# A change to a kernel

A Trainium2 kernel in Tile. Each change is traced through the code before it is run; then its result is given, and at the end why.

## The inputs

From the reference program:

~~~python
D_MODEL = 1024
BATCH = 1
SEQ = 256
DEPTH = 2
N_EVEN = (DEPTH + 1) // 2
N_ODD = DEPTH // 2
NSA_HEADS = 8
NSA_KV_HEADS = 2
NSA_GROUP = NSA_HEADS // NSA_KV_HEADS
NSA_HEAD_DIM = 64
CMP_BLOCK = 32
CMP_STRIDE = 16
SLC_BLOCK = 64
SLC_TOP_N = 16
SLC_LOCAL = 2
WINDOW = 512
Q_BLOCK = 128
FORCED_SCORE = 1e6
GDN_HEADS = 4
GDN_HEAD_DIM = 128
GDN_CONV = 4
GDN_CHUNK = 64
POOL_SIZES = (2, 4, 8, 16)
POOL_GROUP = D_MODEL // 4
D_FF = 2816
N_EXPERTS = 8
TOP_K = 2
D_FF_EXPERT = 3584
ROPE_THETA = 10000.0
LN_EPS = 1e-5
NORM_EPS = 1e-6
DN_ALPHA = (2 * DEPTH) ** 0.25
DN_BETA = (8 * DEPTH) ** -0.25
NSA_Q = NSA_HEADS * NSA_HEAD_DIM
NSA_KV = NSA_KV_HEADS * NSA_HEAD_DIM
NSA_GATES = 3 * NSA_HEADS
GDN_W = GDN_HEADS * GDN_HEAD_DIM
IN_SPLITS = (NSA_Q,) + (NSA_KV,) * 6 + (NSA_GATES,) + (GDN_W,) * 4 + (GDN_HEADS, GDN_HEADS)
D_IN = sum(IN_SPLITS)
D_MIX = NSA_Q + GDN_W
kernel_name = "hybrid_nsa_gdn_pool_moe"
F32 = jnp.float32
~~~

The reference program's inputs, by name, type and shape:

~~~text
x: float32 [1, 256, 1024]
ev_w_in: float32 [1, 1024, 3360]
ev_cmp_pe_k: float32 [1, 32, 64]
ev_cmp_w_k: float32 [1, 32, 64, 64]
ev_cmp_pe_v: float32 [1, 32, 64]
ev_cmp_w_v: float32 [1, 32, 64, 64]
ev_conv_w: float32 [1, 4, 1536]
ev_a_log: float32 [1, 4]
ev_dt_bias: float32 [1, 4]
ev_gdn_norm: float32 [1, 128]
ev_w_out: float32 [1, 1024, 1024]
ev_ln1_g: float32 [1, 1024]
ev_ln1_b: float32 [1, 1024]
ev_ffn_wg: float32 [1, 1024, 2816]
ev_ffn_wu: float32 [1, 1024, 2816]
ev_ffn_wd: float32 [1, 2816, 1024]
ev_ln2_g: float32 [1, 1024]
ev_ln2_b: float32 [1, 1024]
od_pool_w: float32 [1, 4, 256, 256]
od_pool_scale: float32 [1, 1024]
od_ln1_g: float32 [1, 1024]
od_ln1_b: float32 [1, 1024]
od_router_w: float32 [1, 1024, 8]
od_exp_wg: float32 [1, 8, 1024, 3584]
od_exp_wu: float32 [1, 8, 1024, 3584]
od_exp_wd: float32 [1, 8, 3584, 1024]
od_ln2_g: float32 [1, 1024]
od_ln2_b: float32 [1, 1024]
~~~

## The kernel

This version passes the check below. Parts that the changes do not touch are left out, as marked.

~~~python
import math
from contextlib import ExitStack, contextmanager
from types import SimpleNamespace
import numpy as np
import concourse.bass as bass
import concourse.tile as tile
from concourse import mybir
from concourse._compat import with_exitstack
F32 = mybir.dt.float32
F32R = mybir.dt.float32r
I32 = mybir.dt.int32
BF16 = mybir.dt.bfloat16
AF = mybir.ActivationFunctionType
OP = mybir.AluOpType
AX = mybir.AxisListType
PSUM = bass.MemoryType.PSUM
P = 128
S = 256
TT = S // P
D = 1024
KT = D // P
NH, NKV, HD = 8, 2, 64
NCMP, CSTRIDE = 15, 16
GH = 4
CH = 64
DFF = 2816
NE = 8
DFE = 3584
ALPHA = 4.0 ** 0.25
LN_EPS = 1e-5
NORM_EPS = 1e-6
RSQRT_SEED = 0x5F3759DF - (1 << 22) - (1 << 31)
BIG = 1e30
POOL_SIZES = (2, 4, 8, 16)
STG = 2048
HALF = STG // 2
FIRST = 600000
C = 96
ROUNDS = -(-S // C)
def _constants():
# ... lines 41 to 43 left out
    same = (col // CH) == (row // CH)
# ... lines 45 to 51 left out
    def table(pos):
        ang = (pos.astype(np.float32)[:, None] * inv[None, :]).astype(np.float32).astype(np.float64)
        c, s = np.cos(ang), np.sin(ang)
        return np.concatenate([c, c], 1), np.concatenate([-s, s], 1)
# ... lines 56 to 74 left out
    for b in (2, 4, 8, 16, 32):
        m = np.arange(HD) // b
        lv.append(((col // (2 * b)) == m[None, :]) & ((col // b) % 2 == 1))
    parts["lx"] = np.concatenate(lv, 1) * 1.0
    offs, mats, o = {}, [], 0
    for k, v in parts.items():
        offs[k] = (o, v.shape[1])
        o += v.shape[1]
        mats.append(np.broadcast_to(v, (P, v.shape[1])))
    consts = np.ascontiguousarray(np.concatenate(mats, 1).astype(np.float32))
    t = np.arange(S)
# ... lines 86 to 92 left out
CONSTS, OFFS, BANDS = _constants()
@with_exitstack
def hybrid_kernel(ctx, tc, consts, bands, x, ev_w_in, ev_cmp_pe_k, ev_cmp_w_k, ev_cmp_pe_v, ev_cmp_w_v, ev_conv_w,
                  ev_a_log, ev_dt_bias, ev_gdn_norm, ev_w_out, ev_ln1_g, ev_ln1_b, ev_ffn_wg, ev_ffn_wu,
                  ev_ffn_wd, ev_ln2_g, ev_ln2_b, od_pool_w, od_pool_scale, od_ln1_g, od_ln1_b, od_router_w,
                  od_exp_wg, od_exp_wu, od_exp_wd, od_ln2_g, od_ln2_b, out):
    nc = tc.nc
    V, A, T, DMA = nc.vector, nc.scalar, nc.tensor, nc.sync
    persist = ctx.enter_context(tc.tile_pool(name="persist", bufs=1))
    wpool = ctx.enter_context(tc.tile_pool(name="wpool", bufs=4))
    stage_a = ctx.enter_context(tc.tile_pool(name="stage_a", bufs=4))
    ps_tp = ctx.enter_context(tc.tile_pool(name="ps_tp", bufs=2, space=PSUM))
    gone = [0]
    @contextmanager
    def urgent(offset):
        with tc.high_priority(offset - gone[0]):
            first = tc.cur_priority
            yield
            gone[0] += tc.cur_priority - first
    stages = [(stage_a, 4)]
    ring = []
    def stage_tile():
        if not ring:
            for pool, n in stages:
                ring.extend([pool] * n)
        return ring.pop(0).tile([P, STG], F32, name="stg", tag="stg")
    def halves(t, b):
        return r3(t[:, :HALF], b), r3(t[:, HALF:], b)
    def bank(name, pool=None):
        return (pool or ps_mm).tile([P, 512], F32, name=name, tag="bank")
    def r3(ap, b):
        return ap.rearrange("p (a b) -> p a b", b=b)
    def wchunk(loads, b, after=None):
        st = stage_tile()
        width = sum(n for _, n in loads)
        o = 0
        a = None
        for src, n in loads:
            assert src.shape[0] == P
            k = src.shape[1]
            assert n == src.shape[2]
            a = k
            DMA.dma_start(out=r3(st[:, :k * b], b)[:, :, o:o + n], in_=src)
            o += n
        assert o == b
        parts = []
        step = max(1, a // 2) if a * b > HALF else a
        for a0 in range(0, a, step):
            n = step * b
            wh = wpool.tile([P, HALF], F32R, name="wh", tag="wh")
            wl = wpool.tile([P, HALF], F32R, name="wl", tag="wl", bufs=4)
            src = st[:, a0 * b:a0 * b + n]
            with tc.high_priority(100000):
                split(wh[:, :n], wl[:, :n], src, after)
            h3, l3 = r3(wh[:, :n], b), r3(wl[:, :n], b)
            parts += [(h3[:, i], l3[:, i]) for i in range(step)]
        return parts
    def split(hi, lo, src, after=None):
        if after is None:
            A.copy(out=hi, in_=src)
        else:
            A.activation(hi, src, AF.Copy, scale=after)
        V.tensor_tensor(out=lo, in0=src, in1=hi.bitcast(F32), op=OP.subtract)
    def mm3(acc, lh, ll, rh, rl, first, last):
        T.matmul(acc, lhsT=ll, rhs=rh, start=first, stop=False)
        T.matmul(acc, lhsT=lh, rhs=rl, start=False, stop=False)
        T.matmul(acc, lhsT=lh, rhs=rh, start=False, stop=last)
    def krows(w):
        return w.rearrange("(k p) n -> p k n", p=P)
    def bcast_rows(v, n):
        return bass.AP(tensor=v.tensor, offset=v.offset, ap=[[0, P], [1, n]])
    def rsqrt(pool, v, scale, eps, shape, tag):
        t = pool.tile(shape, F32, name=tag + "t", tag=tag + "t")
        y = pool.tile(shape, F32, name=tag + "y", tag=tag + "y")
        z = pool.tile(shape, F32, name=tag + "z", tag=tag + "z")
        V.tensor_scalar(t, v, 0.5 * scale, 0.5 * eps, op0=OP.mult, op1=OP.add)
        V.tensor_scalar(y.bitcast(I32), t.bitcast(I32), -0.5, float(RSQRT_SEED), op0=OP.mult, op1=OP.add)
        for _ in range(3):
            if shape[1] == 1:
                V.scalar_tensor_tensor(z, y, y, t, op0=OP.mult, op1=OP.mult)
            else:
                V.tensor_tensor(out=z, in0=y, in1=y, op=OP.mult)
                V.tensor_tensor(out=z, in0=z, in1=t, op=OP.mult)
            V.scalar_tensor_tensor(y, z, -1.5, y, op0=OP.add, op1=OP.mult)
        return y
    def residual_norm(pool, t, accs, g, b, tmp, alpha=ALPHA, y=None, sums=None, mid=None, then=None):
        r = xt[:, t, :] if y is None else y
        sm_ = pool.tile([P, 2], F32, name="lnsm", tag="lnsm") if sums is None else sums
        if sums is None:
            for nb in range(2):
                xs_ = r[:, nb * 512:(nb + 1) * 512]
                V.scalar_tensor_tensor(xs_, xs_, alpha, accs[nb], op0=OP.mult, op1=OP.add, accum_out=sm_[:, nb:nb + 1])
        V.tensor_scalar(sm_[:, 0:1], sm_[:, 0:1], sm_[:, 1:2], -1.0 / D, op0=OP.add, op1=OP.mult)
        junk = pool.tile([P, D], BF16, name="lnjk", tag="lnjk", bufs=1)
        vs = pool.tile([P, 1], F32, name="lnvs", tag="lnvs")
        A.activation(junk, r, AF.Square, bias=sm_[:, 0:1], accum_out=vs)
        V.scalar_tensor_tensor(tmp, r, sm_[:, 0:1], g, op0=OP.add, op1=OP.mult)
        if mid is not None:
            mid()
        rstd = rsqrt(pool, vs, 1.0 / D, LN_EPS, [P, 1], "lnr")
        if then is not None:
            then(rstd)
        for nb in range(2):
            hs_ = slice(nb * 512, (nb + 1) * 512)
            V.scalar_tensor_tensor(r[:, hs_], tmp[:, hs_], rstd, b[:, hs_], op0=OP.mult, op1=OP.add)
        return rstd
    def load_pair(v1, v2, t=None):
        t = stage_tile() if t is None else t
        DMA.dma_start(out=t[:, :D], in_=bcast_rows(v1, D))
        DMA.dma_start(out=t[:, D:], in_=bcast_rows(v2, D))
        return t[:, :D], t[:, D:]
    def load_vec(pool, v, tag, n=D):
        t = pool.tile([P, n], F32, name=tag, tag=tag)
        DMA.dma_start(out=t, in_=bcast_rows(v, n))
        return t
    NCON, NKEEP = consts.shape[1], OFFS["rc"][0]
    keep = persist.tile([P, NKEEP], F32, name="keep")
    DMA.dma_start(out=keep[:, :P], in_=consts[:, :P])
    xt = persist.tile([P, TT, D], F32, name="xt")
    xv = x[0].rearrange("(t p) d -> p t d", p=P)
    for t in range(TT):
        DMA.dma_start(out=xt[:, t, :], in_=xv[:, t, :])
    def cst(name, rows=P):
        o, n = OFFS[name]
        return keep[:rows, o:o + n] if o < NKEEP else con[:rows, o - NKEEP:o - NKEEP + n]
    ident = cst("ident")
    def transpose_x(src, hi, lo, t, f32=None):
        for g in range(KT // 4):
            tp = bank("xtp", ps_tp)
            for j in range(4):
                k = 4 * g + j
                T.transpose(tp[:, j * P:(j + 1) * P], src[:, k * P:(k + 1) * P], ident)
            v = r3(tp, P)
            sl = (slice(None), slice(4 * g, 4 * g + 4), slice(t * P, (t + 1) * P))
            if f32 is not None:
                A.copy(out=f32[:, 4 * g:4 * g + 4, :], in_=v)
            else:
                split(hi[sl], lo[sl], v)
    front = ExitStack()
    fps = ExitStack()
    ps_mm = fps.enter_context(tc.tile_pool(name="ps_fm", bufs=3, space=PSUM))
    ps_g = fps.enter_context(tc.tile_pool(name="ps_g", bufs=3, space=PSUM))
    fp = front.enter_context(tc.tile_pool(name="front", bufs=1, side="right"))
    fw = front.enter_context(tc.tile_pool(name="fwork", bufs=2, side="right"))
    con = fp.tile([P, NCON - NKEEP], F32, name="con")
    xh = fp.tile([P, KT, S], F32R, name="xh")
    xl = fp.tile([P, KT, S], F32R, name="xl")
    w_in = krows(ev_w_in[0])
    for t in range(TT):
        transpose_x(xt[:, t, :], xh, xl, t)
    gatew = wchunk([(w_in[:, :, 1280:1304], 24), (w_in[:, :, 3352:3360], 8)], 32)
    cwr = fp.tile([48, P], F32, name="cwr")
    DMA.dma_start(out=cwr, in_=ev_conv_w[0].rearrange("j (b p) -> (j b) p", p=P))
    dtb = load_vec(fp, ev_dt_bias[0], "dtb", GH)
    alog = load_vec(fp, ev_a_log[0], "alog", GH)
    kw = [wchunk([(w_in[:, :, 1816:2072], 256)], 256)]
    DMA.dma_start(out=con, in_=consts[:, NKEEP:])
    kw.append(wchunk([(w_in[:, :, 2072:2328], 256)], 256))
    gnorm = load_vec(fp, ev_gdn_norm[0], "gnorm", P)
    DMA.dma_start(out=keep[:, P:], in_=consts[:, P:NKEEP])
    pek = fp.tile([16, 2, P], F32, name="pek")
    DMA.dma_start(out=pek[:, 0], in_=ev_cmp_pe_k[0].rearrange("(a b) d -> a (b d)", b=2))
    DMA.dma_start(out=pek[:, 1], in_=ev_cmp_pe_v[0].rearrange("(a b) d -> a (b d)", b=2))
    tp = bank("cwt", ps_tp)
    T.transpose(tp[:, :48], cwr, cst("ident", 48)[:, :48])
    cw = fp.tile([P, 48], F32, name="cw")
    A.copy(out=cw, in_=tp[:, :48])
    h4 = [P, GH, P]
    sm = [P, TT, GH]
    def col4(ap):
        return ap[:, :, None].to_broadcast(h4)
    def row4(ap):
        return ap[:, None, :].to_broadcast(h4)
    def gt(name, t):
        return fp.tile(h4, F32, name=f"{name}{t}", tag=f"{name}{t}")
    def conv_proj(kind, loaded=None):
        ys = fp.tile([P, GH, S], F32, name="ys%d" % kind)
        for c in range(2):
            c0 = 1304 + kind * 512 + c * 256
            wc = loaded[c] if loaded else wchunk([(w_in[:, :, c0:c0 + 256], 256)], 256)
            for b in range(2):
                h = 2 * c + b
                bi = kind * 4 + h
                acc = bank("accg")[:, :S]
                for k in range(KT):
                    mm3(acc, wc[k][0][:, b * P:(b + 1) * P], wc[k][1][:, b * P:(b + 1) * P], xh[:, k, :], xl[:, k, :],
                        k == 0, k == KT - 1)
                y = ys[:, h, :]
                with tc.high_priority(100):
                    A.activation(y, acc, AF.Copy, scale=cw[:, 36 + bi:37 + bi])
                    for j, s in ((2, 1), (1, 2), (0, 3)):
                        V.scalar_tensor_tensor(y[:, s:], acc[:, :S - s], cw[:, j * 12 + bi:j * 12 + bi + 1], y[:, s:],
                                               op0=OP.mult, op1=OP.add)
        A.activation(ys, ys, AF.Silu)
        return ys
    tok, gd = {(i, t): gt("tok%d" % i, t) for i in (1, 2) for t in range(TT)}, {0: {}, 1: {}}
    E = SimpleNamespace()
    ss = fp.tile([P, 2, TT, GH], F32, name="ss")
    def tokens(kind, ys):
        for t in range(TT):
            tp = r3(bank("gtp", ps_g), P)
            for h in range(GH):
                T.transpose(tp[:, h, :], ys[:, h, t * P:(t + 1) * P], ident)
            if kind == 2:
                V.tensor_tensor(out=tok[2, t], in0=tp, in1=col4(E.betar[:, t, :]), op=OP.mult)
                continue
            for h in range(GH):
                jk = fw.tile([P, P], BF16, name="jk", tag="jk", bufs=1)
                A.activation(jk, tp[:, h, :], AF.Square, accum_out=ss[:, kind, t, h:h + 1])
            if kind == 1:
                A.copy(out=tok[1, t], in_=tp)
    acc = bank("accs")[:32, :S]
    for k in range(KT):
        mm3(acc, *gatew[k], xh[:, k, :], xl[:, k, :], k == 0, k == KT - 1)
    smT = fp.tile([32, S], F32, name="smT")
    A.copy(out=smT, in_=acc)
    tp = bank("smt", ps_tp)
    for t in range(TT):
        T.transpose(tp[:, t * 32:(t + 1) * 32], smT[:, t * P:(t + 1) * P], cst("ident", 32)[:, :32])
    small = fp.tile([P, TT, 32], F32, name="small")
    A.copy(out=small, in_=r3(tp[:, :64], 32))
    sg = fp.tile([P, TT, 28], F32, name="sg")
    beta = sg[:, :, 24:28]
    gg = fp.tile(sm, F32, name="gg")
    with tc.high_priority(300):
# ... lines 318 to 320 left out
        nea = fp.tile([P, GH], F32, name="nea")
        A.activation(nea, alog, AF.Exp)
        ad = fp.tile(sm, F32, name="ad")
        V.tensor_tensor(out=ad, in0=small[:, :, 28:32], in1=dtb[:, None, :].to_broadcast(sm), op=OP.add)
        u1 = fp.tile(sm, F32, name="u1")
        V.scalar_tensor_tensor(u1, ad, -1.0, ad, op0=OP.mult, op1=OP.max)
        A.activation(u1, u1, AF.Exp, scale=-1.0)
        w1 = fp.tile(sm, F32, name="w1")
        V.tensor_scalar(w1, u1, 1.0, None, op0=OP.add)
        lnw = fp.tile(sm, F32, name="lnw")
        A.activation(lnw, w1, AF.Ln)
        V.tensor_scalar(w1, w1, -1.0, None, op0=OP.add)
        z0 = fp.tile(sm, F32, name="z0")
# ... lines 334 to 345 left out
        gcl = fp.tile([P, TT, 8], F32, name="gcl")
# ... lines 347 to 349 left out
    for t in range(TT):
        gr = r3(bank("gr", ps_g), P)
        for h in range(GH):
            T.matmul(gr[:, h, :], lhsT=gg[:, t, h:h + 1].to_broadcast([P, P]), rhs=cst("ucum"), start=True,
                     stop=True)
# ... lines 355 to 360 left out
        A.activation(d2, d2, AF.Exp)
        egr.append(e)
        dec.append(d1)
        dect.append(d2)
    ekd = fp.tile(sm, F32, name="ekd")
    V.tensor_tensor(out=ekd, in0=gcl[:, :, 4:8], in1=gc, op=OP.subtract)
    A.activation(ekd, ekd, AF.Exp)
    beg = fp.tile(sm, F32, name="beg")
    A.activation(beg, gc, AF.Exp)
    ysk = conv_proj(1, kw)
    with tc.high_priority(600):
        tokens(1, ysk)
        betar2 = fp.tile(sm, F32, name="betar2")
# ... lines 374 to 376 left out
        for t in range(TT):
            g = gd[t]
            kk = r3(bank("kk", ps_g), P)
            lm = dec[t]
            for h in range(GH):
                kh = ysk[:, h, t * P:(t + 1) * P]
                T.matmul(kk[:, h, :], lhsT=kh, rhs=kh, start=True, stop=True)
                V.scalar_tensor_tensor(lm[:, h, :], kk[:, h, :], betar2[:, t, h:h + 1], lm[:, h, :],
                                       op0=OP.mult, op1=OP.mult)
            tp = r3(bank("ltp", ps_g), P)
            for h in range(GH):
                T.transpose(tp[:, h, :], lm[:, h, :], ident)
            lt = gt("lt", t)
# ... lines 390 to 394 left out
        def transposed(t):
            tp = r3(bank("ttp", ps_tp), P)
            for h in range(GH):
                T.transpose(tp[:, h, :], gd[t]["Tm"][:, h, :], ident)
            A.copy(out=gd[t]["Tt"], in_=tp)
        for t in range(TT):
            transposed(t)
        for lvl in range(5):
            b = 2 << lvl
            for t in range(TT):
                g = gd[t]
                left = g["Tm"].rearrange("p h (n s b) -> p h n s b", s=2, b=b)[:, :, :, 0, :]
                xp = r3(bank("xp", ps_g)[:, :GH * HD], HD)
                for h in range(GH):
                    T.matmul(xp[:, h, :], lhsT=g["lt"][:, h, :], rhs=left[:, h], start=True, stop=True)
                xs = fw.tile([P, GH, HD], F32, name="xs", tag="xs")
                V.tensor_tensor(out=xs, in0=xp,
                                in1=cst("lx")[:, None, lvl * HD:(lvl + 1) * HD].to_broadcast([P, GH, HD]), op=OP.mult)
                yp = r3(bank("yp", ps_g)[:, :GH * HD], HD)
                for h in range(GH):
                    T.matmul(yp[:, h, :], lhsT=g["Tt"][:, h, :], rhs=xs[:, h, :], start=True, stop=True)
                V.tensor_tensor(out=left, in0=left, in1=yp.rearrange("p h (n b) -> p h n b", b=b), op=OP.subtract)
                transposed(t)
    def rope(src, nh, ctab, stab, rows, dst):
        t1 = fw.tile([P, 8, HD], F32, name="rp1", tag="rp1", bufs=1)
        t2 = fw.tile([P, 8, HD], F32, name="rp2", tag="rp2", bufs=1)
        t1, t2 = t1[:rows, :nh], t2[:rows, :nh]
        hf = HD // 2
        cb = ctab[:, None, :].to_broadcast([rows, nh, HD])
        sb = stab[:, None, :].to_broadcast([rows, nh, HD])
        V.tensor_tensor(out=t1, in0=src, in1=cb, op=OP.mult)
        V.tensor_tensor(out=t2[:, :, :hf], in0=src[:, :, hf:], in1=sb[:, :, :hf], op=OP.mult)
        V.tensor_tensor(out=t2[:, :, hf:], in0=src[:, :, :hf], in1=sb[:, :, hf:], op=OP.mult)
        for d in dst:
            V.tensor_tensor(out=d, in0=t1, in1=t2, op=OP.add)
    def tok_proj(c0, width, name="accn"):
        accs = [bank(name) for _ in range(TT)]
        if width == 512:
            parts = [(w_in[:, 4 * c:4 * c + 4, c0:c0 + 512], 4 * c) for c in range(2)]
        else:
            parts = [(w_in[:, :, c0:c0 + width], 0)]
        for src, k0 in parts:
            wc = wchunk([(src, width)], width)
            for t in range(TT):
                for k in range(len(wc)):
                    kk_ = k0 + k
                    mm3(accs[t][:, :width], xh[:, kk_, t * P:(t + 1) * P], xl[:, kk_, t * P:(t + 1) * P],
                        *wc[k], kk_ == 0, kk_ == KT - 1)
        return accs
    rc, rs = r3(cst("rc"), HD), r3(cst("rs"), HD)
    qT = fp.tile([P, 4, S], F32, name="nqT")
    KTt = fp.tile([P, NKV, 2, S], F32, name="nkT")
    Vt = fp.tile([P, TT, 2, NKV, HD], F32, name="nV")
    kraw = fp.tile([P, TT, 2, P], F32, name="kraw")
    def keys(br):
        for t in range(TT):
            kd2 = fw.tile([P, NKV, 2, HD], F32, name="kd2", tag="kd2")
            rope(r3(kraw[:, t, br], HD), NKV, rc[:, t, :], rs[:, t, :], P, [kd2[:, :, 0, :], kd2[:, :, 1, :]])
            tp = bank("ktp")
            for kv in range(NKV):
                T.transpose(tp[:, kv * P:(kv + 1) * P], kd2[:, kv].rearrange("p a b -> p (a b)"), ident)
            A.copy(out=KTt[:, :, br, t * P:(t + 1) * P], in_=r3(tp[:, :256], P))
    def delta_q():
        E.ysq = conv_proj(0)
        with tc.high_priority(900):
            tokens(0, E.ysq)
            rn = rsqrt(fp, ss, 1.0, NORM_EPS, [P, 2, TT, GH], "l2")
            E.betar = fp.tile(sm, F32, name="betar")
            V.tensor_tensor(out=E.betar, in0=rn[:, 1], in1=beta, op=OP.mult)
            E.rnq = fp.tile(sm, F32, name="rnq")
            V.tensor_scalar(E.rnq, rn[:, 0], float(P) ** -0.5, None, op0=OP.mult)
            V.tensor_tensor(out=beg, in0=beg, in1=betar2, op=OP.mult)
    def delta_v():
        E.ysv = conv_proj(2)
    def delta_rule():
        with tc.high_priority(0):
            tokens(2, E.ysv)
            for t in range(TT):
# ... lines 473 to 477 left out
                wb = r3(bank("wb", ps_g), P)
                for h in range(GH):
                    T.matmul(wb[:, h, :], lhsT=kbg[:, h, :], rhs=g["Tt"][:, h, :], start=True, stop=True)
                wT = gt("lt", t)
                A.copy(out=wT, in_=wb)
                ub = r3(bank("ub", ps_g), P)
                for h in range(GH):
                    T.matmul(ub[:, h, :], lhsT=g["Tt"][:, h, :], rhs=vb[:, h, :], start=True, stop=True)
                u = gt("dec", t)
# ... lines 487 to 489 left out
                ib = r3(bank("ib", ps_g), P)
                for h in range(GH):
                    T.matmul(ib[:, h, :], lhsT=ysk[:, h, ts_], rhs=E.ysq[:, h, ts_], start=True, stop=True)
                itr = dect[t]
# ... lines 494 to 499 left out
            for t in range(TT):
# ... lines 501 to 503 left out
                for c in range(P // CH):
                    r = slice(c * CH, (c + 1) * CH)
                    if state is None:
                        V.tensor_copy(vn[r], g["u"][r])
                    else:
                        sp = r3(bank("sp", ps_g), P)
                        for h in range(GH):
                            T.matmul(sp[r, h, :], lhsT=g["wT"][:, h, r], rhs=state[:, h, :], start=True, stop=True)
                        V.tensor_tensor(out=vn[r], in0=g["u"][r], in1=sp[r], op=OP.subtract)
                    if t < TT - 1 or c < P // CH - 1:
                        kv = r3(bank("kv", ps_g), P)
                        for h in range(GH):
                            T.matmul(kv[:, h, :], lhsT=g["kd"][r, h, :], rhs=vn[r, h, :], start=True, stop=True)
                        nst = fw.tile(h4, F32, name="state", tag="state")
                        if state is None:
                            A.copy(out=nst, in_=kv)
                        else:
                            last = c * CH + CH - 1
                            for h in range(GH):
                                V.scalar_tensor_tensor(nst[:, h, :], state[:, h, :], egr[t][:, h, last:last + 1],
                                                       kv[:, h, :], op0=OP.mult, op1=OP.add)
                    for h in range(GH):
                        if state is not None:
                            T.matmul(ob[r, h, :], lhsT=g["qg"][:, h, r], rhs=state[:, h, :], start=True, stop=False)
# ... lines 528 to 531 left out
                A.copy(out=o, in_=ob)
                E.og.append(o)
    def z_gate():
        E.zt = fp.tile([P, TT, 512], F32, name="zt")
        accs = tok_proj(2840, 512, "accz")
        for t in range(TT):
            A.activation(E.zt[:, t, :], accs[t], AF.Silu)
            zz = r3(E.zt[:, t, :], P)
            V.tensor_tensor(out=zz, in0=zz, in1=row4(gnorm), op=OP.mult)
    def sparse_qkv():
        accs = tok_proj(512, 512)
        E.cds = {}
        for t in range(TT):
            for i in range(2):
                E.cds[t, i] = fw.tile([P, NKV, 2, HD], F32, name="cd", tag="cd", bufs=4)
                A.copy(out=E.cds[t, i], in_=r3(accs[t][:, i * P:(i + 1) * P], HD)[:, :, None, :].to_broadcast([P, NKV, 2, HD]))
            A.copy(out=kraw[:, t, 0], in_=accs[t][:, 256:384])
            A.copy(out=Vt[:, t, 0].rearrange("p a b -> p (a b)"), in_=accs[t][:, 384:512])
        accs = tok_proj(1024, 256)
        for t in range(TT):
            A.copy(out=kraw[:, t, 1], in_=accs[t][:, :P])
            A.copy(out=Vt[:, t, 1].rearrange("p a b -> p (a b)"), in_=accs[t][:, P:256])
        accs = tok_proj(0, 512)
        for t in range(TT):
            qr = fw.tile([P, NH, HD], F32, name="qr", tag="qr")
            rope(r3(accs[t], HD), NH, rc[:, t, :], rs[:, t, :], P, [qr])
            tp = r3(bank("qtp"), P)
            for j in range(4):
                T.transpose(tp[:, j, :], qr[:, 2 * j:2 * j + 2, :].rearrange("p a b -> p (a b)"), ident)
            A.copy(out=qT[:, :, t * P:(t + 1) * P], in_=tp)
    def sparse_keys():
        keys(0)
        keys(1)
        E.KC = fp.tile([P, 32], F32, name="KC")
        E.VC = fp.tile([P, 4, HD], F32, name="VC")
        for i, wsrc in enumerate((ev_cmp_w_k, ev_cmp_w_v)):
# ... lines 568 to 576 left out
            pe = fw.tile([P, 16], F32, name="pe", tag="pe")
            A.copy(out=pe, in_=pt[:, :16])
            tb = fw.tile([P, 16, NKV, 16], F32, name="tb", tag="qr")
# ... lines 580 to 592 left out
            if i == 0:
                kcd = fw.tile([32, 2, HD], F32, name="kcd", tag="kcd", bufs=1)
# ... lines 595 to 598 left out
            else:
                v32 = fw.tile([32, HD], F32, name="v32", tag="v32", bufs=1)
# ... lines 601 to 606 left out
    def delta_out():
        with tc.high_priority(30):
            so = fp.tile(sm, F32, name="so")
            for t in range(TT):
                for h in range(GH):
                    jk = fw.tile([P, P], BF16, name="jk", tag="jk", bufs=1)
# ... lines 613 to 615 left out
            for t in range(TT):
                zz = r3(E.zt[:, t, :], P)
                tp = r3(bank("otp", ps_g), P)
                for h in range(GH):
                    V.scalar_tensor_tensor(E.og[t][:, h, :], E.og[t][:, h, :], rn[:, t, h:h + 1], zz[:, h, :],
                                           op0=OP.mult, op1=OP.mult)
                    T.transpose(tp[:, h, :], E.og[t][:, h, :], ident)
                split(oth[:, 4:8, t * P:(t + 1) * P], otl[:, 4:8, t * P:(t + 1) * P], tp)
    E.gates = sg[:, :, 0:24].rearrange("p t (h c) -> p t h c", c=3)
    oth, otl = xh, xl
    def compressed():
        E.PCT = fp.tile([P, 2, S], F32, name="PCT")
        cneg, cval = r3(cst("cneg"), 16), r3(cst("cval"), 16)
        c8 = [P, NH, 16]
        for t in range(TT):
# ... lines 631 to 636 left out
            s1 = fw.tile(c8, F32, name="cs1", tag="cs1")
            m1 = fw.tile([P, NH], F32, name="cm1", tag="cm1")
# ... lines 639 to 645 left out
            d1 = fw.tile([P, NH], F32, name="cd1", tag="cd1")
# ... lines 647 to 650 left out
            pc = fw.tile([P, NH, 32], F32, name="pc", tag="pc")
# ... lines 652 to 662 left out
    def attend(pair):
# ... lines 664 to 666 left out
        for t in range(TT):
# ... lines 668 to 671 left out
            for hh, sb in enumerate(sbs):
                dg = sb[:, :, t * P:nk]
                V.tensor_tensor(out=dg, in0=dg, in1=causal[:, None, :].to_broadcast([P, 2, P]), op=OP.add)
                mx = fw.tile([P, 2], F32, name="nmx", tag="nmx", bufs=4)
                V.tensor_reduce(out=mx, in_=sb, axis=AX.X, op=OP.max)
                V.tensor_scalar(mx, mx, -(HD ** -0.5), None, op0=OP.mult)
                pr = fw.tile([P, 2, S], F32, name="npr", tag="npr", bufs=4)
                sm_ = fw.tile([P, 2], F32, name="nsm", tag="nsm", bufs=4)
# ... lines 680 to 688 left out
        for hh in range(2):
            for br in range(2):
                tp = bank("npt", ps_tp)
                for t in range(TT):
                    for kb in range(t + 1):
                        o = t * P if kb == 0 else S
                        T.transpose(tp[:, o:o + P], prs[hh, t][:, br, kb * P:(kb + 1) * P], ident)
                pts[hh, br] = fw.tile([P, 3 * P], F32, name="npT", tag="npT", bufs=4)
# ... lines 697 to 703 left out
            for hh, hp in enumerate(rows):
                T.matmul(ob[hp, P:S], lhsT=Vt[:, 1, br, kv, :], rhs=pts[hh, br][:, S:], start=False, stop=br == 1)
        split(oth[:, pair, :], otl[:, pair, :], ob)
    def ahead(section, offset):
        with tc.high_priority(offset):
            section()
    delta_q()
    ahead(sparse_qkv, 400)
    ahead(delta_v, 400)
    ahead(sparse_keys, 900)
    delta_rule()
    ahead(z_gate, 600)
    delta_out()
    ahead(compressed, 300)
    for pair in range(NH // 2):
        attend(pair)
    w_out = krows(ev_w_out[0])
    def out_half(c, nb, pool):
        wc = wchunk([(w_out[:, 4 * c:4 * c + 4, nb * 512:(nb + 1) * 512], 512)], 512)
        accs = []
        for t in range(TT):
            acc = bank("acco", pool)
            for k in range(4):
                kk_ = 4 * c + k
                mm3(acc, oth[:, kk_, t * P:(t + 1) * P], otl[:, kk_, t * P:(t + 1) * P], *wc[k], k == 0, k == 3)
            accs.append(acc)
        return accs
    for nb in range(2):
        for t, acc in enumerate(out_half(1, nb, (ps_g, ps_mm)[nb])):
            xs_ = xt[:, t, nb * 512:(nb + 1) * 512]
            V.scalar_tensor_tensor(xs_, xs_, ALPHA, acc, op0=OP.mult, op1=OP.add)
    g1, b1 = load_pair(ev_ln1_g[0], ev_ln1_b[0])
    wo = [wchunk([(w_out[:, 0:4, nb * 512:(nb + 1) * 512], 512)], 512) for nb in range(2)]
    accs = []
    for t in range(TT):
        for nb in range(2):
            acc = bank("acco", (ps_mm, ps_g)[t])
            for k in range(4):
                mm3(acc, oth[:, k, t * P:(t + 1) * P], otl[:, k, t * P:(t + 1) * P], *wo[nb][k], k == 0, k == 3)
            accs.append(acc)
    front.close()
    lnp = ctx.enter_context(tc.tile_pool(name="lnp", bufs=2))
    late = ctx.enter_context(tc.tile_pool(name="late", bufs=1))
    stage_b = ctx.enter_context(tc.tile_pool(name="stage_b", bufs=7))
    stages.append((stage_b, 7))
    NF = DFF // P
    ffn = ExitStack()
    mp = ctx.enter_context(tc.tile_pool(name="mp", bufs=1, side="right"))
    hid = [ffn.enter_context(tc.tile_pool(name="hid%d" % i, bufs=1, side="right")) for i in range(5)]
    def m_tile(i, name, dt=F32):
        return mp.tile([P, STG], dt, name=name, tag="m%d" % i)
    def h_tile(i, name, dt=F32):
        return hid[i].tile([P, STG], dt, name=name, tag="h")
    xh, xl = (r3(m_tile(i, "x1", F32R), S) for i in range(2))
    tmp = r3(h_tile(1, "tmp"), D)
    with tc.high_priority(FIRST):
        for t in range(TT):
            residual_norm(lnp, t, accs[2 * t:2 * t + 2], g1, b1, tmp[:, t], 1.0)
            transpose_x(xt[:, t, :], xh, xl, t)
    fps.close()
    ps_mm = ctx.enter_context(tc.tile_pool(name="ps_mm", bufs=6, space=PSUM))
    hh_, hl_ = [], []
    fg, fu, fd = krows(ev_ffn_wg[0]), krows(ev_ffn_wu[0]), krows(ev_ffn_wd[0])
    def swiglu_block(gacc, uacc, width, hi, lo, n=P):
        hs = late.tile([P, 512], F32, name="hs", tag="hs", bufs=2)
        hs = hs[:n, :width]
        A.activation(hs, gacc[:n, :width], AF.Silu)
        V.tensor_tensor(out=hs, in0=hs, in1=uacc[:n, :width], op=OP.mult)
        tp = bank("htp", ps_tp)
        for j in range(width // P):
            T.transpose(tp[:, j * n:(j + 1) * n], hs[:, j * P:(j + 1) * P], cst("ident", n)[:, :n])
        split(hi, lo, r3(tp[:, :width // P * n], n))
    for f0 in range(0, DFF, 512):
        width = min(512, DFF - f0)
        ac = {}
        for nm, wsrc in (("g", fg), ("u", fu)):
            for t in range(TT):
                ac[nm, t] = bank("acc" + nm)
            if width == 512:
                parts = [(wsrc[:, 4 * c:4 * c + 4, f0:f0 + 512], 4 * c) for c in range(2)]
            else:
                parts = [(wsrc[:, :, f0:f0 + width], 0)]
            if f0 == 0 and nm == "g":
                parts = [(sum((wchunk([(src, width)], width) for src, _ in parts), []), 0)]
            for src, k0 in parts:
                wc = src if f0 == 0 and nm == "g" else wchunk([(src, width)], width)
                for t in range(TT):
                    for k in range(len(wc)):
                        kk_ = k0 + k
                        mm3(ac[nm, t][:, :width], xh[:, kk_, t * P:(t + 1) * P], xl[:, kk_, t * P:(t + 1) * P],
                            *wc[k], kk_ == 0, kk_ == KT - 1)
        hbh, hbl = halves(m_tile(2, "hhl", F32R) if f0 == 2048 else h_tile((1, 2, 3, 4, 0, 0)[f0 // 512], "hhl", F32R), S)
        for t in range(TT):
            sl = (slice(None), slice(0, width // P), slice(t * P, (t + 1) * P))
# ... lines 798 to 800 left out
    def pool_weights():
        st = stage_tile()
        DMA.dma_start(out=r3(st, 256), in_=od_pool_w[0].rearrange("g (c p) d -> p (g c) d", p=P))
        sc = stage_tile()[:, :D]
        DMA.dma_start(out=sc, in_=bcast_rows(od_pool_scale[0], D))
        v = st.rearrange("p (g c d) -> p g c d", c=2, d=256)
        s4 = sc.rearrange("p (g d) -> p g d", d=256)[:, :, None, :].to_broadcast([P, 4, 2, 256])
        V.tensor_tensor(out=v, in0=v, in1=s4, op=OP.mult)
        split(xh, xl, r3(st, 256))
        return [(xh[:, i], xl[:, i]) for i in range(8)]
    accs = {(t, nb): bank("accd") for t in range(TT) for nb in range(2)}
    def down(t, f, w):
        for nb in range(2):
            hs_ = slice(nb * 512, (nb + 1) * 512)
            mm3(accs[t, nb], hh_[f][:, t * P:(t + 1) * P], hl_[f][:, t * P:(t + 1) * P], w[0][:, hs_], w[1][:, hs_],
                done[t] == 0, done[t] == NF - 1)
        done[t] += 1
    done = [0, 0]
    order = list(range(16, NF)) + list(range(16))
    for f in order[:-4:2]:
        wc = wchunk([(fd[:, f:f + 2, :], D)], D)
        for t in range(TT):
            for i in range(2):
                down(t, f + i, wc[i])
    wc = sum((wchunk([(fd[:, f:f + 2, :], D)], D) for f in order[-4::2]), [])
    for t in range(TT):
        for f, w in zip(order[-4:], wc):
# ... lines 828 to 833 left out
    def pool_mean(t):
        yh, yl = (r3(wpool.tile([P, HALF], F32R, name="y", tag=n), P) for n in ("wh", "wl"))
# ... lines 836 to 847 left out
    def pool_mix(yh, yl):
        accs = []
        for nb in range(2):
            acc = bank("accp")
            for g in range(2):
                for c in range(2):
                    k = 4 * nb + 2 * g + c
                    mm3(acc[:, g * 256:(g + 1) * 256], yh[:, k], yl[:, k],
                        *pwc[k], c == 0, c == 1)
            accs.append(acc)
        return accs
    rw = late.tile([P, KT, NE], F32, name="rw")
    DMA.dma_start(out=rw, in_=krows(od_router_w[0]))
    b8 = late.tile([P, TT * C], F32, name="b8", tag="oh")[:KT, :P]
    DMA.dma_start(out=b8, in_=od_ln1_b[0].rearrange("(k p) -> k p", p=P))
    tp = bank("b8t", ps_tp)
    T.transpose(tp[:, :KT], b8, cst("ident", KT)[:, :KT])
    bcol = late.tile([P, KT], F32, name="bcol")
    A.copy(out=bcol, in_=tp[:, :KT])
    tp = bank("brw", ps_tp)
    for k in range(KT):
        T.matmul(tp[:, :NE], lhsT=bcol[:, k:k + 1].to_broadcast([P, P]), rhs=rw[:, k, :], start=k == 0, stop=k == KT - 1)
    brw = late.tile([P, NE], F32, name="brw")
    A.copy(out=brw, in_=tp[:, :NE])
    cbf = late.tile([P, 2, P], BF16, name="cbf")
# ... lines 873 to 875 left out
    pcol = late.tile([P, 1], F32, name="pcol")
    number = late.tile([P, TT], BF16, name="number")
    junk = lnp.tile([P, D], BF16, name="lnjk", tag="lnjk", bufs=1)[:, :P]
# ... lines 879 to 881 left out
    means, mixed = [], []
    tmp = r3(h_tile(1, "tmp"), D)
    for t in range(TT):
        with urgent(FIRST):
            residual_norm(lnp, t, [accs[t, nb] for nb in range(2)], g2, b2, tmp[:, t])
            means.append(pool_mean(t))
    for t in range(TT):
        with urgent(FIRST):
            mixed.append(pool_mix(*means[t]))
    e3 = [P, TT, NE]
    lgs = late.tile(e3, F32, name="lgs")
    route = late.tile([P, 3, TT, NE], F32, name="route")
    rank, sel, gate = route[:, 0], route[:, 1], route[:, 2]
    selb = late.tile(e3, BF16, name="selb")
    tri = r3(cst("tri"), NE)
    for t in range(TT):
        with urgent(FIRST):
            lg = bank("lg")
            x2T = r3(wpool.tile([P, HALF], F32, name="x2T", tag="wh"), P)
            tmp = wpool.tile([P, D], F32, name="tmp3", tag="wl")
            def logits():
                transpose_x(tmp, None, None, t, f32=x2T)
                for k in range(KT):
                    T.matmul(lg[:, :NE], lhsT=x2T[:, k, :], rhs=rw[:, k, :], start=k == 0, stop=k == KT - 1)
            def choose(rstd):
                V.scalar_tensor_tensor(lgs[:, t, :], lg[:, :NE], rstd, brw, op0=OP.mult, op1=OP.add)
                li = lgs[:, t, None, :].to_broadcast([P, NE, NE])
                lj = lgs[:, t, :, None].to_broadcast([P, NE, NE])
                eq = late.tile([P, NE, NE], F32, name="eq", tag="eq", bufs=2)
                V.tensor_tensor(out=eq, in0=li, in1=lj, op=OP.is_equal)
                V.tensor_tensor(out=eq, in0=eq, in1=tri, op=OP.mult)
                gr_ = late.tile([P, NE, NE], F32, name="gr_", tag="gr_", bufs=2)
# ... lines 914 to 917 left out
                V.tensor_scalar(sel[:, t], sel[:, t], 1.5, None, op0=OP.is_lt)
            residual_norm(lnp, t, mixed[t], g3, b3, tmp, mid=logits, then=choose)
    with urgent(FIRST):
        rk = bank("rk")
# ... lines 922 to 927 left out
        after = late.tile([P, 1], F32, name="after")
        V.tensor_scalar(after, sel[:, 1, 0:1], 0.0, 1.0, op0=OP.mult, op1=OP.add)
    ffn.close()
    stage_c = [ctx.enter_context(tc.tile_pool(name="stage_c%d" % i, bufs=1, side="right")) for i in range(5)]
    stages += [(stage_c[i], 1) for i in (3, 4, 0, 1, 2)]
    rowbuf = r3(m_tile(0, "rowbuf"), D)
    ehl = m_tile(1, "ehl", F32R)
    eh, el = (r3(ehl[:, o:o + KT * C], C) for o in (0, KT * C))
    hbc = m_tile(2, "hbc", F32R)
    hbd = late.tile([P, 2, 4 * C], F32R, name="hbd")
    pairs = [(r3(h, C), r3(l, C)) for h, l in ((hbc[:, 0:4 * C], hbc[:, 4 * C:8 * C]), (hbc[:, 8 * C:12 * C], hbc[:, 12 * C:16 * C]),
                                               (hbc[:, 16 * C:20 * C], ehl[:, 2 * KT * C:2 * KT * C + 4 * C]), (hbd[:, 0], hbd[:, 1]))]
    turn = [0]
    def hpair():
        turn[0] = (turn[0] + 1) % 4
        return pairs[turn[0]]
    def bc(ap):
        return ap[:, :, None].to_broadcast(e3)
# ... lines 946 to 949 left out
    def slots(e, dt=F32):
        oh = late.tile([P, TT * C], F32, name="oh", tag="oh")
        oh = r3(oh if dt is F32 else oh[:, :C].bitcast(dt), C)
        for t in range(TT):
            V.tensor_scalar(oh[:, t, :], iota[:, :C], rank[:, t, e:e + 1], sel[:, t, e:e + 1], op0=OP.is_equal, op1=OP.mult)
        return oh
    def places(oh):
        tp = bank("ohT", ps_tp)
        for t in range(TT):
            T.transpose(tp[:C, t * P:(t + 1) * P], oh[:, t, :], ident)
        ot = late.tile([P, S], F32R, name="ot", tag="ot")[:C]
        A.copy(out=ot, in_=tp[:C, :S])
        return ot
    def gather(e):
        oh = slots(e)
        for half in range(2):
            gb = r3(bank("gb", ps_tp)[:, :4 * C], C)
            for j in range(4):
                k = 4 * half + j
                for t in range(TT):
                    T.matmul(gb[:, j, :], lhsT=xt[:, t, k * P:(k + 1) * P], rhs=oh[:, t, :],
                             start=t == 0, stop=t == TT - 1)
            split(eh[:, 4 * half:4 * half + 4, :], el[:, 4 * half:4 * half + 4, :], gb)
        return oh
    def fetch(e):
        ohb = slots(e, BF16)
        ix = bank("ix", ps_tp)[:C, 0:1]
        for t in range(TT):
            T.matmul(ix, lhsT=ohb[:, t, :], rhs=number[:, t:t + 1], start=t == 0, stop=t == TT - 1)
        idx = late.tile([P, 1], I32, name="idx", tag="idx")[:C]
        V.tensor_copy(idx, ix)
        nc.gpsimd.indirect_dma_start(out=rowbuf[:C, 0], out_offset=None, in_=xd,
                                     in_offset=bass.IndirectOffsetOnAxis(ap=idx, axis=0))
    def turned():
        for half in range(2):
            gb = bank("gb", ps_tp)
            for j in range(4):
                k = 4 * half + j
                T.transpose(gb[:, j * C:(j + 1) * C], rowbuf[:C, 0, k * P:(k + 1) * P], cst("ident", C)[:, :C])
            split(eh[:, 4 * half:4 * half + 4, :], el[:, 4 * half:4 * half + 4, :], r3(gb[:, :4 * C], C))
    BLOCKS = [(f0, min(1024, DFE - f0)) for f0 in range(0, DFE, 1024)]
    def expert(wg, wu, wd, ahead=None, after=None, during=None):
        dacc = []
        def up_block(b):
# ... lines 994 to 996 left out
            for nm, wsrc in (("g", wg), ("u", wu)):
                ac[nm] = [bank("acc" + nm)[:C] for _ in range(width // 512)]
                first = (after,) if after is not None and nm == "g" and b == 0 else ()
                for c in range(KT // nk):
                    wc = wchunk([(wsrc[:, nk * c:nk * c + nk, f0:f0 + width], width)], width, *first)
                    for k in range(nk):
                        kk_ = nk * c + k
                        for i, acc in enumerate(ac[nm]):
                            hs_ = slice(i * 512, (i + 1) * 512)
                            mm3(acc, eh[:, kk_, :], el[:, kk_, :], wc[k][0][:, hs_], wc[k][1][:, hs_],
                                kk_ == 0, kk_ == KT - 1)
            made = []
            for ga, ua in zip(ac["g"], ac["u"]):
                made.append(hpair())
                swiglu_block(ga, ua, 512, *made[-1], C)
            return made
        def down_block(b, made):
# ... lines 1014 to 1016 left out
            f0, width = BLOCKS[b][0] // P, BLOCKS[b][1] // P
            loads = [wd[:, f0 + f:f0 + f + 2, :] for f in range(0, width, 2)]
            wcs = [wchunk([(src, D)], D) for src in loads] if last else None
            for nbs in ([0], [1]) if last else ([0, 1],):
                for c, src in enumerate(loads):
                    wc = wcs[c] if last else wchunk([(src, D)], D)
                    for k in range(2):
                        hb, hc = made[(2 * c + k) // 4]
                        f = (2 * c + k) % 4
                        for nb in nbs:
                            hs_ = slice(nb * 512, (nb + 1) * 512)
                            mm3(dacc[nb], hb[:, f, :], hc[:, f, :], wc[k][0][:, hs_], wc[k][1][:, hs_],
                                b == 0 and c == 0 and k == 0, last and c == len(loads) - 1 and k == 1)
        prev = up_block(0)
        if during is not None:
# ... lines 1032 to 1042 left out
    def store(e, dacc):
        for nb in range(2):
            A.copy(out=rowbuf[:C, 1, nb * 512:(nb + 1) * 512], in_=dacc[nb])
        nc.gpsimd.dma_start(out=yd[1 + e * C:1 + (e + 1) * C, :], in_=rowbuf[:C, 1])
    def scatter(dacc, ot, gcol):
        for nb in range(2):
            yh_, yl_ = (hbc[:C, (2 * nb + i) * 512:(2 * nb + i + 1) * 512] for i in range(2))
            split(yh_, yl_, dacc[nb])
            for t in range(TT):
                sb = bank("scat", ps_tp)
                T.matmul(sb, lhsT=ot[:, t * P:(t + 1) * P], rhs=yl_, start=True, stop=False)
                T.matmul(sb, lhsT=ot[:, t * P:(t + 1) * P], rhs=yh_, start=False, stop=True)
                xs_ = yt[:, t, nb * 512:(nb + 1) * 512]
                V.scalar_tensor_tensor(xs_, sb, gcol[:, t:t + 1], xs_, op0=OP.mult, op1=OP.add,
                                       accum_out=sums[:, t, nb:nb + 1])
    eg, eu, ed = od_exp_wg[0], od_exp_wu[0], od_exp_wd[0]
    sums = late.tile([P, TT, 2], F32, name="sums")
# ... lines 1060 to 1063 left out
    nmax = late.tile([P, 1], I32, name="nmax")
    V.tensor_reduce(out=nmax, in_=rk[:, 16:24], axis=AX.X, op=OP.max)
    pick = late.tile([P, 2, TT, NE], F32, name="pick")
    twoi = late.tile([P, 2, TT], I32, name="twoi")
    gates = late.tile([P, 2, TT], F32, name="gates")
    def picks(made):
        m0 = late.tile([P, TT], F32, name="m0")
        late1 = late.tile([P, 2], F32, name="late1")
        V.tensor_scalar(late1[:, 0:1], el[:, KT - 1, 0:1].bitcast(F32), 0.0, 1.0, op0=OP.mult, op1=OP.add)
        V.tensor_scalar(late1[:, 1:2], late1[:, 0:1], float(C), None, op0=OP.mult)
        V.tensor_scalar(gate, lgs, late1[:, 0:1], None, op0=OP.mult)
# ... lines 1075 to 1084 left out
        two = late.tile([P, 2, TT], F32, name="two")
# ... lines 1086 to 1099 left out
    def collect():
        kept["yt"] = r3(m_tile(0, "yt"), D)
        stages.remove((stage_c[2], 1))
        ring[:] = [pool for pool in ring if pool is not stage_c[2]]
        kept["rows"] = r3(stage_c[2].tile([P, STG], F32, name="rows", tag="stg"), D)
        for i, rows in enumerate((kept["yt"], kept["rows"])):
            for t in range(TT):
                nc.gpsimd.indirect_dma_start(out=rows[:, t, :], out_offset=None, in_=yd,
                                             in_offset=bass.IndirectOffsetOnAxis(ap=twoi[:, i, t:t + 1], axis=0))
    def add_up(made):
        one = late.tile([P, 1], F32, name="one")
        V.tensor_scalar(one, made[0][0][:, 0, 0:1].bitcast(F32), 1.0, 1.0, op0=OP.max, op1=OP.min)
        V.tensor_scalar(gates, gates, one, None, op0=OP.mult)
        yb, rows = kept["yt"], kept["rows"]
        for t in range(TT):
            V.tensor_scalar(yb[:, t, :], yb[:, t, :], gates[:, 0, t:t + 1], None, op0=OP.mult)
            V.scalar_tensor_tensor(yb[:, t, :], rows[:, t, :], gates[:, 1, t:t + 1], yb[:, t, :], op0=OP.mult, op1=OP.add)
        for t in range(TT):
            V.scalar_tensor_tensor(yb[:, t, :], xt[:, t, :], ALPHA, yb[:, t, :], op0=OP.mult, op1=OP.add)
    for e in range(NE):
        end = e == NE - 1
        if end:
            collect()
        dacc = expert(krows(eg[e]), krows(eu[e]), krows(ed[e]), None if end else e + 1, after if e == 0 else None,
                      {0: picks, NE - 1: add_up}.get(e))
        if not end:
# ... lines 1126 to 1130 left out
    g4, b4 = load_pair(od_ln2_g[0], od_ln2_b[0], stage_c[0].tile([P, STG], F32, name="g4b4", tag="stg"))
    tmp4 = r3(stage_c[1].tile([P, STG], F32, name="tmp4", tag="stg"), D)
    most = nc.values_load(nmax[0:1, 0:1], min_val=0, max_val=S)
    with tc.If(most > C):
        ring.clear()
        stages[:] = [(stage_a, 4)]
        with tc.For_i(0, ROUNDS - 1, 1):
            V.tensor_scalar(rank, rank, -float(C), None, op0=OP.add)
            with tc.For_i(0, NE, 1) as i:
                def sub(w):
                    return w[bass.ds(i, 1)].rearrange("o (k p) n -> p (o k) n", p=P)
                ot = places(gather(0))
                scatter(expert(sub(eg), sub(eu), sub(ed)), ot, gate[:, :, 0])
                sh = late.tile([P, 3, TT, NE], F32, name="sh", tag="sh")
# ... lines 1145 to 1148 left out
    for t in range(TT):
        residual_norm(lnp, t, None, g4, b4, tmp4[:, t], y=yt[:, t, :], sums=sums[:, t, :])
        for nb in range(2):
            hs_ = slice(nb * 512, (nb + 1) * 512)
            DMA.dma_start(out=ov[:, t, hs_], in_=yt[:, t, hs_])
_INS = ['x', 'ev_w_in', 'ev_cmp_pe_k', 'ev_cmp_w_k', 'ev_cmp_pe_v', 'ev_cmp_w_v', 'ev_conv_w', 'ev_a_log',
# ... lines 1155 to 1157 left out
_OUTS = [((1, 256, 1024), 'float32')]
def kernel(**inputs):
# ... lines 1160 to 1166 left out
    for name, a in (("consts", CONSTS), ("bands", BANDS)):
        arrays[f"in_{name}_dram"] = a
        args.append(nc.dram_tensor(f"in_{name}_dram", a.shape, _mybir.dt.from_np(a.dtype), kind="ExternalInput").ap())
    for name in _INS:
        a = _np.ascontiguousarray(inputs[name])
        arrays[f"in_{name}_dram"] = a
        args.append(nc.dram_tensor(f"in_{name}_dram", a.shape, _mybir.dt.from_np(a.dtype), kind="ExternalInput").ap())
    for i, (shape, dtype) in enumerate(_OUTS):
        dt = _mybir.dt.from_np(_np.dtype(dtype))
        args.append(nc.dram_tensor(f"out_{i}_dram", shape, dt, kind="ExternalOutput").ap())
# ... lines 1177 to 1182 left out
~~~

## The check

Each version is built for the chip and then run in the instruction-level simulator with its race detector on. The run must end, and the outputs must be finite and agree with the reference within bounds. A version can fail by a data race, a semaphore race, a deadlock, NaN or inf, wrong values, a read of memory that it has not written, or a refusal by the build. The simulator fills memory that was never written with NaN and refuses most reads of bytes that still belong to an earlier tile. Tile gives a tile its slot at its first write; tiles of one tag take their slots in the order in which the code first writes them, while other ready work may be reordered; a deadlock over slots is found when the kernel is built.

## Change 1, to the kernel above

~~~diff
--- before.py
+++ after.py
@@ -122,7 +122,7 @@
         return (pool or ps_mm).tile([P, 512], F32, name=name, tag="bank")
     def r3(ap, b):
         return ap.rearrange("p (a b) -> p a b", b=b)
-    def wchunk(loads, b, after=None):
+    def wchunk(loads, b, after=None, homes=None):
         st = stage_tile()
         width = sum(n for _, n in loads)
         o = 0
@@ -139,8 +139,11 @@
         step = max(1, a // 2) if a * b > HALF else a
         for a0 in range(0, a, step):
             n = step * b
-            wh = wpool.tile([P, HALF], F32R, name="wh", tag="wh")
-            wl = wpool.tile([P, HALF], F32R, name="wl", tag="wl", bufs=4)
+            if homes:
+                wh, wl = homes.pop(0)
+            else:
+                wh = wpool.tile([P, HALF], F32R, name="wh", tag="wh")
+                wl = wpool.tile([P, HALF], F32R, name="wl", tag="wl", bufs=4)
             src = st[:, a0 * b:a0 * b + n]
             with tc.high_priority(100000):
                 split(wh[:, :n], wl[:, :n], src, after)
@@ -235,8 +238,8 @@
     fp = front.enter_context(tc.tile_pool(name="front", bufs=1, side="right"))
     fw = front.enter_context(tc.tile_pool(name="fwork", bufs=2, side="right"))
     con = fp.tile([P, NCON - NKEEP], F32, name="con")
-    xh = fp.tile([P, KT, S], F32R, name="xh")
-    xl = fp.tile([P, KT, S], F32R, name="xl")
+    xh = fp.tile([P, KT, S], F32R, name="xh", tag="xh")
+    xl = fp.tile([P, KT, S], F32R, name="xl", tag="xl")
     w_in = krows(ev_w_in[0])
     for t in range(TT):
         transpose_x(xt[:, t, :], xh, xl, t)
@@ -266,7 +269,7 @@
     def gt(name, t):
         return fp.tile(h4, F32, name=f"{name}{t}", tag=f"{name}{t}")
     def conv_proj(kind, loaded=None):
-        ys = fp.tile([P, GH, S], F32, name="ys%d" % kind)
+        ys = fp.tile([P, GH, S], F32, name="ys%d" % kind, tag="ys%d" % kind)
         for c in range(2):
             c0 = 1304 + kind * 512 + c * 256
             wc = loaded[c] if loaded else wchunk([(w_in[:, :, c0:c0 + 256], 256)], 256)
@@ -733,7 +736,11 @@
             xs_ = xt[:, t, nb * 512:(nb + 1) * 512]
             V.scalar_tensor_tensor(xs_, xs_, ALPHA, acc, op0=OP.mult, op1=OP.add)
     g1, b1 = load_pair(ev_ln1_g[0], ev_ln1_b[0])
-    wo = [wchunk([(w_out[:, 0:4, nb * 512:(nb + 1) * 512], 512)], 512) for nb in range(2)]
+    woh, wol = (fp.tile([P, KT, S], F32R, name="wo" + n, tag=n).rearrange("p a b -> p (a b)") for n in ("xh", "xl"))
+    ysr = [fp.tile([P, GH, S], F32R, name="woy%d" % i, tag="ys%d" % i).rearrange("p a b -> p (a b)") for i in range(3)]
+    homes = [(woh[:, :HALF], wol[:, :HALF]), (woh[:, HALF:], wol[:, HALF:]), (ysr[0], ysr[1]),
+             (ysr[2], wpool.tile([P, HALF], F32R, name="wl", tag="wl", bufs=4))]
+    wo = [wchunk([(w_out[:, 0:4, nb * 512:(nb + 1) * 512], 512)], 512, homes=homes) for nb in range(2)]
     accs = []
     for t in range(TT):
         for nb in range(2):
~~~

### Trace

1. The diff, hunk by hunk.
- Hunk 1: `wchunk` gains the argument `homes=None`.
- Hunk 2: with a non-empty `homes`, each part takes `wh, wl = homes.pop(0)` in place of new `wpool` tiles of tags `wh` and `wl`.
- Hunk 3: the front `xh` and `xl` (`[P, 8, 256]` F32R, pool `fp`, `bufs=1`) get the explicit tags `xh` and `xl`.
- Hunk 4: `ys` (`[P, 4, 256]` F32, pool `fp`) gets the tags `ys0`, `ys1`, `ys2`.
- Hunk 5: new `fp` tiles `woh`, `wol` in tags `xh`, `xl`; three `ysr` tiles in tags `ys0` to `ys2`; one `wpool` tile of tag `wl`. The two `wo` chunks split into these four pairs. No PSUM bank or semaphore is touched.

2. Hunks 1 and 2: does `homes` hold as many pairs as are popped? Each `wo` call loads `w_out[:, 0:4, nb*512:(nb+1)*512]`, so `a = 4`, `b = 512`. Since `a * b = 2048 > HALF = 1024`, `step = 2`, `a0` takes 0 and 2, and `n = 1024`.
- nb = 0, a0 = 0: `woh[:, :1024]`, `wol[:, :1024]`, serving k = 0, 1.
- nb = 0, a0 = 2: `woh[:, 1024:]`, `wol[:, 1024:]`, serving k = 2, 3.
- nb = 1, a0 = 0: `ysr[0]`, `ysr[1]`.
- nb = 1, a0 = 2: `ysr[2]` and the `wl` tile.

Four pops meet four entries. Every other caller passes no `homes` and takes the old branch; the positional `*first` in `up_block` still lands on `after`.

3. Are the new operands legal? `woh` flattens to 8 × 256 = 2048 columns, two halves of 1024. Each `ysr` flattens to 4 × 256 = 1024 columns, exactly `n`. All are F32R in SBUF on 128 partitions. `split` writes `hi` with `A.copy(out=hi, in_=src)` on ScalarE and `lo` with `V.tensor_tensor(out=lo, in0=src, in1=hi.bitcast(F32), ...)` on VectorE, both inputs starting at partition 0. All 1024 columns of each home are written by that split before `mm3` reads `*wo[nb][k]`, so no unwritten byte is read under the new names.

4. Space. `woh` is 2048 × 4 = 8192 bytes a partition, equal to `xh`. Each `ysr` is 1024 × 4 = 4096 bytes, equal to `ys`. No tag grows, so no sum is needed.

5. Hunk 3 with hunk 5: tag `xh` has one slot, because `fp = ... tc.tile_pool(name="front", bufs=1, side="right")` and `woh` passes no `bufs`. The slot goes to `xh` at its first write in `transpose_x(xt[:, t, :], xh, xl, t)`. `woh` can take it only when `xh` is released, that is after the last instruction that touches `xh`. The question: who touches `xh` last?

6. The line `oth, otl = xh, xl` makes `oth` the same tile as `xh` and `otl` the same as `xl`. Its later accessors under the names `oth` and `otl`:
- `delta_out`: `split(oth[:, 4:8, t * P:(t + 1) * P], otl[:, 4:8, ...], tp)` writes rows 4 to 7.
- `attend`: `split(oth[:, pair, :], otl[:, pair, :], ob)` writes rows 0 to 3 for pair = 0 to 3.
- `out_half(1, nb, ...)` reads rows `kk_` = 4 to 7.
- The loop after `wo`: `mm3(acc, oth[:, k, t * P:(t + 1) * P], otl[:, k, t * P:(t + 1) * P], *wo[nb][k], k == 0, k == 3)` reads rows 0 to 3.

The rebinding `xh, xl = (r3(m_tile(i, "x1", F32R), S) ...)` comes after `front.close()` and leaves `oth` and `otl` on the front tiles. The last accessors are therefore the matmuls of that final loop.

7. That loop by hand, with `mm3(acc, lh, ll, rh, rl, ...)`.
- t = 0, nb = 0, k = 0: the first matmul has `lhsT=ll` = `otl[:, 0, 0:128]` (tile `xl`) and `rhs=rh` = `woh` columns 0 to 511. The second has `lhsT=lh` = `oth[:, 0, 0:128]` (tile `xh`) and `rhs=rl` = `wol` columns 0 to 511. The third has `lhsT=oth[:, 0, 0:128]` (tile `xh`) and `rhs=rh` (tile `woh`).
- t = 0, nb = 0, k = 2: `oth[:, 2, 0:128]` with `woh` columns 1024 to 1535.
- t = 1, nb = 0, k = 3: `oth[:, 3, 128:256]` with `woh` columns 1536 to 2047.
- Last trip, t = 1, nb = 1, k = 3: `oth[:, 3, 128:256]` with `ysr[2]` and the `wl` tile.

The third matmul of the very first trip reads `xh` and `woh` in one instruction, and both tiles belong to the one-slot tag `xh`.

8. Following it to the end. The `A.copy` that first writes `woh` needs the slot of tag `xh`. The slot frees only after all readers of `xh` finish, among them that third matmul. That matmul needs the data the `A.copy` writes into `woh`. The cycle is: copy into `woh`, release of `xh`, third matmul, copy into `woh`. Reordering cannot break it, since a single instruction needs both tiles live. `tc.high_priority(100000)` around `split` changes priority only and adds no slot.

Tag `xl` closes a second cycle. The subtract into `wol` needs the release of `xl`, which needs the first matmul of k = 1 at t = 0, nb = 0 (reading `otl[:, 1, 0:128]`). That matmul accumulates into the same `acc` after the second matmul of k = 0, which reads `wol`. The subtract also reads `woh`, which never gets written. This is a deadlock over slots, which is found when the kernel is built.

9. Hunk 4 with `ysr`: does the same trap hold for `ys0` to `ys2`? The printed readers are `tokens(kind, ys)`, the `kk` matmuls on `ysk`, and the `ib` matmul with `lhsT=ysk[:, h, ts_], rhs=E.ysq[:, h, ts_]` in `delta_rule`. All are traced before `wo` and none reads a `ysr` tile, so on the printed lines these slots free in time. Parts of `delta_rule`, `delta_out` and `attend` are left out and are not judged; they too run before the `wo` line.

10. The extra `wl` tile is created early but takes its slot at its first write, in the last pop. Tag `wl` has 4 slots, and the two `out_half(1, ...)` calls used four tiles whose readers do not depend on `wo`. One slot frees once `out_half(1, 0, ...)` finishes its k = 0, 1 matmuls, so this allocation is met.

11. Neighbours on the engines. No instruction is added or removed; four ScalarE copies and four VectorE subtracts only change destination. The two staging tiles from `stage_tile()` and the `acco` banks are as before, though the first staging tile would stay held behind the stuck split.

12. Weighing. Counts, shapes, dtypes and space hold (steps 2 to 4), and the `ys` and `wl` reuse closes (steps 9 and 10). The one fault is the reuse of tags `xh` and `xl` while `oth` and `otl` still live there. It is certain on every schedule, since one matmul reads two tiles of a one-slot tag. It arises at build time, ahead of any race, stale read or wrong value a run could show. The forecast is a deadlock over the `xh` slot, reported by the build.

Verdict before the run: it deadlocks (chance of passing: 2 in 100).

### Result

The version deadlocked.

~~~text
DeadlockException: Deadlock detected!
Tile woxh_2152 (needed by I-2160, InstTensorCopy from kernel.py::155) is waiting for a slot of tag 'xh' of pool 'front' (bufs=1); all of that tag's slots are held by xh_85.
Tile stg_2435 (needed by I-2436, InstDMACopy from kernel.py::135) is waiting for a slot of tag 'stg' (without tag= or offset=, a tile's tag is its name) of pool 'stage_a' (bufs=4); all of that tag's slots are held by stg_2149, stg_2158, stg_2341, stg_2401.
Tile wl_2348 (needed by I-2350, InstTensorTensor from kernel.py::158) is waiting for a slot of tag 'wl' (without tag= or offset=, a tile's tag is its name) of pool 'wpool' (bufs=4); all of that tag's slots are held by wl_2157, wl_2334, wl_2338, wl_2344.
Tile wh_2403 (needed by I-2405, InstTensorCopy from kernel.py::155) is waiting for a slot of tag 'wh' (without tag= or offset=, a tile's tag is its name) of pool 'wpool' (bufs=4); all of that tag's slots are held by wh_2333, wh_2337, wh_2343, wh_2347.
If the tiles on a line above must be live at the same time, raise bufs= for their tag or give some of them another tag.
  line 1184, in kernel: with _tile.TileContext(nc, schedule_with_timeline_sim=True) as tc:
~~~

## Trying a fix

Step 8 already found this fault: `woxh_2152`, needed by I-2160 at line 155, waits for tag `xh` (`bufs=1`), held by `xh_85`. The `stg`, `wl` and `wh` lines are other waits. Four homes are needed that take no slot from the live `oth` and `otl`.

~~~diff
--- before.py
+++ after.py
@@ -737,7 +737,9 @@
             V.scalar_tensor_tensor(xs_, xs_, ALPHA, acc, op0=OP.mult, op1=OP.add)
     g1, b1 = load_pair(ev_ln1_g[0], ev_ln1_b[0])
-    woh, wol = (fp.tile([P, KT, S], F32R, name="wo" + n, tag=n).rearrange("p a b -> p (a b)") for n in ("xh", "xl"))
+    woh, wol = (w[:, 4:8, :].rearrange("p a b -> p (a b)") for w in (oth, otl))
+    woz = fp.tile([P, TT, 512], F32R, name="woz", tag="zt").rearrange("p a b -> p (a b)")
+    woq = fp.tile([P, 4, S], F32R, name="woq", tag="nqT").rearrange("p a b -> p (a b)")
     ysr = [fp.tile([P, GH, S], F32R, name="woy%d" % i, tag="ys%d" % i).rearrange("p a b -> p (a b)") for i in range(3)]
-    homes = [(woh[:, :HALF], wol[:, :HALF]), (woh[:, HALF:], wol[:, HALF:]), (ysr[0], ysr[1]),
+    homes = [(woh, wol), (woz, woq), (ysr[0], ysr[1]),
              (ysr[2], wpool.tile([P, HALF], F32R, name="wl", tag="wl", bufs=4))]
     wo = [wchunk([(w_out[:, 0:4, nb * 512:(nb + 1) * 512], 512)], 512, homes=homes) for nb in range(2)]
~~~

Rows 4 to 7 of `oth` and `otl` are last read by the two `out_half(1, ...)` calls, so their 1024 columns are rewritten in place without a slot. Tags `zt` and `nqT` hold 4096 bytes each, as the new tiles do; their printed uses precede `wo`. Four pairs still meet four pops and no tag grows. The main risk is a later reader of `qT` on a left-out line, or a second hidden slot wait; both look unlikely. Chance of passing: 88 in 100.

The patched version passed the check.

The pass confirms that the slot cycle is gone and that all four home pairs work together; nothing was run on a chip. The patch cures the fault and keeps the change's aim. The first pair is written over rows 4 to 7 of the live tiles, so its splits wait for the reads of those rows. Sending that pair back to `wpool` would be another place to mend, which no run tried.

## Why change 1 failed

A tile takes its slot at its first write and keeps it until its last accessor ends. With `bufs=1`, two tiles of one tag that a single instruction reads can therefore never both be placed. The line `oth, otl = xh, xl` extends the life of the front tiles to the last matmuls. It stands in the passing kernel too, where all `wo` parts live in `wpool` tags and tag `xh` of `front` has one tile.

On a chip. The build stops while the instructions are being ordered, so no program exists and nothing reaches a chip.

The trace in hindsight. No run contradicts the forecast. Steps 6 to 8 decided the case and hold. The second cycle of step 8, over tag `xl`, is not in the message, so no run shows it alone; the patched version takes no new slot of either tag. Step 9 left printed readers out of its list: in `conv_proj` the `V.scalar_tensor_tensor` taps and `A.activation(ys, ys, AF.Silu)` read `ys` too; they also come before `wo`, so its conclusion stands. Step 11 counts one new destination too many: the last subtract still writes a `wpool` tile of tag `wl`. Step 9 rested partly on left-out lines: the patched version settles the reuse of `ys0`, `ys1` and `ys2`. It also keeps the extra `wl` tile of step 10, and that allocation is met.

To carry over. When a change places a new tile in a tag whose slots are all held by older tiles, as with `bufs=1` and one older tile, follow every alias of the older tiles to their last accesses. If each of those slots is kept by an access that needs the new tile's data, directly or through other instructions, no slot is ever released.
